# A change to a kernel

A Trainium2 kernel in Tile. Each change is traced through the code before it is run; then its result is given, and at the end why.

## The inputs

From the reference program:

~~~python
D_MODEL = 1024
BATCH = 1
SEQ = 512
DEPTH = 2
CHUNK = 64
Q_BLOCK = 128
P_DIM = 256
MLA_HEADS = 8
MLA_NOPE = 64
MLA_ROPE = 32
MLA_V = 64
Q_LORA = 256
KV_LORA = 256
ROPE_BASE = 10000.0
SB_HEADS = 8
SB_DIM = 64
FOX_HEADS = 16
FOX_DIM = 64
D_FF = ((-(-8 * D_MODEL // 3)) + 255) // 256 * 256
DEEPNORM_ALPHA = (2.0 * DEPTH) ** 0.25
DEEPNORM_BETA = (8.0 * DEPTH) ** -0.25
N_EVEN = (DEPTH + 1) // 2
N_ODD = DEPTH // 2
IN_A = Q_LORA + KV_LORA + MLA_ROPE
IN_B = 3 * SB_HEADS * SB_DIM
IN_C = 3 * FOX_HEADS * FOX_DIM + FOX_HEADS
MIX_A = MLA_HEADS * MLA_V + SB_HEADS * SB_DIM
MIX_C = FOX_HEADS * FOX_DIM
kernel_name = "hybrid_mla_stickbreak_fox_deepnorm"
_drawn_inputs = setup_inputs
def setup_inputs(seed: int = 0) -> dict:
    key = jax.random.key(seed)
    ks = iter(jax.random.split(key, 32))
    def dense(shape, fan_in, scale=1.0):
        return jax.random.normal(next(ks), shape, jnp.float32) * (fan_in ** -0.5) * scale
    def gain(shape):
        return 1.0 + 0.02 * jax.random.normal(next(ks), shape, jnp.float32)
    def bias(shape):
        return 0.02 * jax.random.normal(next(ks), shape, jnp.float32)
    return {
        "x": jax.random.normal(next(ks), (BATCH, SEQ, D_MODEL), jnp.float32),
        "p": jax.random.normal(next(ks), (DEPTH, BATCH, SEQ, P_DIM), jnp.float32),
        "a_w_in": dense((N_EVEN, D_MODEL, IN_A + IN_B), D_MODEL),
        "a_q_norm": gain((N_EVEN, Q_LORA)),
        "a_w_uq": dense((N_EVEN, Q_LORA, MLA_HEADS * (MLA_NOPE + MLA_ROPE)), Q_LORA),
        "a_kv_norm": gain((N_EVEN, KV_LORA)),
        "a_w_ukv": dense((N_EVEN, KV_LORA, MLA_HEADS * (MLA_NOPE + MLA_V)), KV_LORA),
        "a_w_out": dense((N_EVEN, MIX_A, D_MODEL), MIX_A, DEEPNORM_BETA),
        "c_w_in": dense((N_ODD, D_MODEL, IN_C), D_MODEL),
        "c_b_f": jax.random.uniform(next(ks), (N_ODD, FOX_HEADS), jnp.float32, 1.0, 4.0),
        "c_w_out": dense((N_ODD, MIX_C, D_MODEL), MIX_C, DEEPNORM_BETA),
        "ffn_w1": dense((DEPTH, D_MODEL, D_FF), D_MODEL),
        "ffn_w3": dense((DEPTH, D_MODEL, D_FF), D_MODEL),
        "ffn_w2": dense((DEPTH, D_FF, D_MODEL), D_FF, DEEPNORM_BETA),
        "ln1_g": gain((DEPTH, D_MODEL)),
        "ln1_b": bias((DEPTH, D_MODEL)),
        "ln2_g": gain((DEPTH, D_MODEL)),
        "ln2_b": bias((DEPTH, D_MODEL)),
        "ple_w_proj": dense((DEPTH, P_DIM, D_MODEL), P_DIM),
        "ple_w_gate": dense((DEPTH, D_MODEL, D_MODEL), D_MODEL),
        "ple_b_gate": bias((DEPTH, D_MODEL)),
    }
def setup_inputs(seed=0):
    import zlib
    import numpy as np
    out = dict(_drawn_inputs(seed))
    spreads = {}
    factors = {'a_q_norm': 8.0, 'a_kv_norm': 8.0, 'ple_b_gate': 8.0}
    for name, (base, spread) in spreads.items():
        noise = np.random.default_rng([zlib.crc32(name.encode()), seed]).standard_normal(out[name].shape)
        drawn = base * np.exp(spread * noise) if base else spread * noise
        out[name] = __import__('jax').numpy.asarray(drawn.astype(out[name].dtype))
    for name, factor in factors.items():
        out[name] = (out[name] * factor).astype(out[name].dtype)
    return out
~~~

## The kernel

This version passes the check below. Parts that the changes do not touch are left out, as marked.

~~~python
from contextlib import ExitStack
import concourse.bass as bass
import concourse.tile as tile
from concourse import mybir
from concourse._compat import with_exitstack
from concourse.masks import make_identity
F32 = mybir.dt.float32
F32R = mybir.dt.float32r
BF16 = mybir.dt.bfloat16
AF = mybir.ActivationFunctionType
ALU = mybir.AluOpType
AX = mybir.AxisListType
P = 128
LINE = 32
S = 512
NT = S // P
D = 1024
KT = D // P
DEPTH = 2
ALPHA = (2.0 * DEPTH) ** 0.25
LN_EPS = 1e-5
RMS_EPS = 1e-6
LAT = 256
NOPE = 64
ROPE = 32
HR = ROPE // 2
MLA_H = 8
MLA_SCALE = float((NOPE + ROPE) ** -0.5)
SB_H = 8
FOX_H = 16
HD = 64
QK_SCALE = HD ** -0.5
DFF = 2816
NEG = -1.0e30
SOFT_CAP = 60.0
QOFF = [0, 128, 384, 768]
WIDE = 1536
AHEAD = 0
@with_exitstack
def trunk(ctx: ExitStack, tc: tile.TileContext, a, out):
    nc = tc.nc
    def pool(name, bufs, **kw):
        return ctx.enter_context(tc.tile_pool(name=name, bufs=bufs, **kw))
    const = pool("const", 1)
    wpool = pool("w", 4)
    act = pool("act", 1)
    dram = pool("dram", 1, space=bass.MemoryType.DRAM)
    psum = pool("psum", 1, space=bass.MemoryType.PSUM)
    acts, dve, gps = nc.scalar, nc.vector, nc.gpsimd
    def temp(name, dtype=F32):
        return act.tile([P, S], dtype, tag="tmp", bufs=4, name=name)
    def wide(name, dtype=F32):
        return act.tile([P, WIDE], dtype, tag="pr", bufs=2, name=name)
    def spare(name, dtype=F32):
        return act.tile([P, D], dtype, tag="pl", bufs=4, name=name)
    def quad(name, dtype=F32R):
        return act.tile([P, 4, S], dtype, tag="qk", bufs=3, name=name)
    def row_tile(name, dtype=F32):
        return act.tile([P, D], dtype, tag="v", bufs=8, name=name)
    def small(n, name):
        return act.tile([P, n], F32, tag="small", bufs=12, name=name, padded_shape=[P, 16])
    def bank(tag, bufs):
        return lambda name: psum.tile([P, S], F32, tag=tag, bufs=bufs, name=name)
    ps_at, ps_o, ps_pq = bank("at", 4), bank("o", 2), bank("pq", 2)
    ident = const.tile([P, P], F32, name="ident")
    make_identity(nc, ident)
    identb = const.tile([P, P], BF16, name="identb")
    nc.gpsimd.tensor_copy(identb, ident)
    def mask_tile(name):
        t = const.tile([P, P], BF16, name=name)
        nc.gpsimd.memset(t, 0.0)
        return t
    mask_fox = mask_tile("mask_fox")
    nc.gpsimd.affine_select(mask_fox, mask_fox, [[-1, P]], ALU.is_ge, NEG, 0, 1)
    mask_sb = mask_tile("mask_sb")
    nc.gpsimd.affine_select(mask_sb, mask_sb, [[1, P]], ALU.is_gt, NEG, 0, -1)
    zeros = mask_tile("zeros")
    scratch = temp("scratch")
    nc.gpsimd.memset(scratch[:, 0:P], -1.0)
    neg_ones = const.tile([P, P], F32R, name="neg_ones")
    nc.vector.tensor_copy(neg_ones, scratch[:, 0:P])
    nc.gpsimd.affine_select(scratch[:, P:2 * P], scratch[:, 0:P], [[-1, P]], ALU.is_ge, 0.0, 0, 1)
    neg_tri = const.tile([P, P], F32R, name="neg_tri")
    nc.vector.tensor_copy(neg_tri, scratch[:, P:2 * P])
    minus_half = const.tile([P, LINE], F32, name="minus_half")[:, 0:1]
    nc.gpsimd.memset(minus_half, -0.5)
    xTh = const.tile([P, KT, S], F32R, name="xTh")
    xTl = const.tile([P, KT, S], F32R, name="xTl")
    x = [const.tile([P, D], F32, name=f"x{t}") for t in range(NT)]
    def split(hi, lo, src, scale=1.0, eng=None):
        if isinstance(scale, float) and scale == 1.0:
            nc.scalar.copy(hi, src)
            (eng or nc.vector).tensor_tensor(lo, src, hi.bitcast(F32), ALU.subtract)
        else:
            nc.scalar.mul(hi, src, scale)
            nc.vector.scalar_tensor_tensor(lo, src, scale, hi.bitcast(F32), ALU.mult, ALU.subtract)
    DENSE = (acts,), (dve, dve, gps)
    STICK = (acts, dve), (gps,)
    MLA = (acts, dve), (gps,)
    FOX = (acts,), (gps,)
    engines, count = [DENSE], [0]
    def wload(src, n, m):
        hi = wpool.tile([P, D], F32R, tag="hi", name="whi")
        lo = wpool.tile([P, D], F32R, tag="lo", name="wlo")
        for c in range(0, n * m, S):
            end = min(c + S, n * m)
            raw = wpool.tile([P, S], F32, tag="raw", bufs=3, name="wraw")[:, 0:end - c]
            nc.sync.dma_start(raw, src[:, c:end])
            count[0] += 1
            eng_hi, eng_lo = (v[count[0] % len(v)] for v in engines[0])
            (eng_hi.copy if eng_hi is acts else eng_hi.tensor_copy)(hi[:, c:end], raw)
            eng_lo.tensor_tensor(lo[:, c:end], raw, hi[:, c:end].bitcast(F32), ALU.subtract)
        return [t[:, 0:n * m].rearrange("p (n m) -> p n m", n=n) for t in (hi, lo)]
    def mm3(o, lhs, rhs, first, last):
        nc.tensor.matmul(o, lhsT=lhs[0], rhs=rhs[1], start=first, stop=False)
        nc.tensor.matmul(o, lhsT=lhs[0], rhs=rhs[0], start=False, stop=False)
        nc.tensor.matmul(o, lhsT=lhs[1], rhs=rhs[0], start=False, stop=last)
    def both(t, f):
        return (f(t[0]), f(t[1]))
    def row_piece(w, k):
        return wload(w[k * P:(k + 1) * P, :], 1, D)
    xT = (xTh, xTl)
    def blk(t):
        return slice(t * P, (t + 1) * P)
    def x_block(k, t):
        return both(xT, lambda v: v[:, k, blk(t)])
    def x_all(k):
        return both(xT, lambda v: v[:, k, :])
    def transpose_x(t, ps_of):
        for half in range(2):
            pt = ps_of("ps_xt").rearrange("p (k q) -> p k q", k=4)
            for k in range(4):
                nc.tensor.transpose(pt[:, k, :], x[t][:, blk(half * 4 + k)], ident)
            ks = slice(half * 4, half * 4 + 4)
            split(xTh[:, ks, blk(t)], xTl[:, ks, blk(t)], pt)
    def broadcast(t, vec):
        nc.gpsimd.dma_start(t, vec.rearrange("(o n) -> o n", o=1).broadcast_to([P, D]))
        return t
    def power(o, base, e):
        nc.gpsimd.tensor_tensor(o, base, e, ALU.pow)
    def layer_norm(t, sums, g, b):
        room = quad("ln", F32).rearrange("p (c h) s -> p c (h s)", c=2)
        xg, dump = room[:, 0], room[:, 1]
        neg_mean, ss, ve, rstd = (small(1, n) for n in ("neg_mean", "ss", "ve", "rstd"))
        nc.vector.tensor_scalar(neg_mean, sums[0], sums[1], -1.0 / D, ALU.add, ALU.mult)
        nc.scalar.activation(dump, x[t], AF.Square, bias=neg_mean, accum_out=ss)
        nc.vector.scalar_tensor_tensor(xg, x[t], neg_mean, g, ALU.add, ALU.mult)
        nc.gpsimd.tensor_scalar(ve, ss, 1.0 / D, LN_EPS, ALU.mult, ALU.add)
        power(rstd, ve, minus_half)
        cut = 768
        dve.scalar_tensor_tensor(x[t][:, :cut], xg[:, :cut], rstd, b[:, :cut], ALU.mult, ALU.add)
        acts.mul(x[t][:, cut:], xg[:, cut:], rstd)
        gps.tensor_tensor(x[t][:, cut:], x[t][:, cut:], b[:, cut:], ALU.add)
    def accumulate(t, half, ps, first, total=None):
        xs = x[t][:, half * S:(half + 1) * S]
        if first:
            nc.vector.scalar_tensor_tensor(xs, xs, ALPHA, ps, ALU.mult, ALU.add)
        elif total is not None:
            nc.vector.scalar_tensor_tensor(xs, xs, 1.0, ps, ALU.mult, ALU.add, accum_out=total)
        else:
            nc.vector.tensor_tensor(xs, xs, ps, ALU.add)
    def row_weights(w, rows):
        pieces = [row_piece(w, r) for r in rows]
        return lambda i, half: both(pieces[i], lambda v: v[:, 0, half * S:(half + 1) * S])
    def project_block(t, lhs, w, first, ps_of, sums=(None, None), halves=(0, 1)):
        n = len(lhs)
        for half in halves:
            ps = ps_of("ps_y")
            for i in range(n):
                mm3(ps, both(lhs[i], lambda v: v[:, blk(t)]), w(i, half), i == 0, i == n - 1)
            accumulate(t, half, ps, first, sums[half])
            yield 640 * n
    def store_values(ps):
        vt = row_tile("val", F32R)
        vv = vt.rearrange("p (h c d) -> p h c d", h=8, c=2)
        split(vv[:, :, 0], vv[:, :, 1], ps.rearrange("p (h d) -> p h d", h=8))
        return vt
    def store_part(vals, t, part, ps):
        if part % 2 == 0:
            vals[t, part // 2] = row_tile("val", F32R)
        vv = vals[t, part // 2].rearrange("p (h c d) -> p h c d", h=8, c=2)[:, 4 * (part % 2):4 * (part % 2) + 4]
        split(vv[:, :, 0], vv[:, :, 1], ps[:, 0:2 * P].rearrange("p (h d) -> p h d", h=4))
    def x_values(vals, part, src, ps_of, more=None):
        m = 2 * P + (more.shape[-1] if more is not None else 0)
        per = D // m
        pieces = [wload(src[:, k * m:min(k + per, KT) * m], min(per, KT - k), m) for k in range(0, KT, per)]
        yield 0
        for t in range(NT):
            ps = ps_of("ps_v")
            for k in range(KT):
                mm3(ps[:, 0:m], x_block(k, t), both(pieces[k // per], lambda v: v[:, k % per, :]), k == 0, k == KT - 1)
            if more is not None:
                nc.vector.tensor_copy(more[:, t, :], ps[:, 2 * P:m])
            store_part(vals, t, part, ps)
            yield 2560
    class Fill:
        def __init__(self):
            self.items, self.done, self.owed, self.primed = [], set(), 0.0, set()
        def add(self, name, gen, after=()):
            self.items.append((name, gen, set(after)))
        def step(self):
# ... lines 202 to 216 left out
        def run(self, ns):
            self.owed += ns
            while self.owed > 0:
                cost = self.step()
                if cost is None:
                    self.owed = 0
                    return
                self.owed -= cost
        def need(self, name):
            while name not in self.done:
                assert self.step() is not None, name
    def first_steps(gen, n):
        for _ in range(n):
            yield next(gen)
    def spread(emb):
        between, after = [2, 2, 2, 1], [0, 0, 0, 1]
        return [lambda t, n=n, end=end: [None for _ in zip(range(n[t]), emb)] if t < end else list(emb)
                for n, end in ((between, NT), (after, NT - 1))]
    low_keys = {}
    def project_qk(dst, hp, i, src, kind, twice):
        piece = wload(src, KT, P)
        yield 0
        if i == 0:
            dst[hp] = quad("qkT")
        else:
            low_keys[kind, hp] = act.tile([P, S], F32R, tag="pT", bufs=7, name="kl")
        t = dst[hp]
        ps = ps_pq("ps_qkT")
        for k in range(KT):
            mm3(ps, both(piece, lambda v: v[:, k, :]), x_all(k), k == 0, k == KT - 1)
            if k % 2 == 1:
                yield 1280
        for j in range(2):
            own, other = slice(j * HD, (j + 1) * HD), slice((1 - j) * HD, (2 - j) * HD)
            hi, dup = t[own, 2 * i + j, :], t[other, 2 * i + j, :]
            if i == 0:
                acts.mul(hi, ps[own], QK_SCALE)
                dve.scalar_tensor_tensor(dup, ps[own], QK_SCALE, hi.bitcast(F32), ALU.mult, ALU.subtract)
            else:
                acts.copy(hi, ps[own])
                if twice[j] is gps:
                    gps.tensor_copy(dup, hi.bitcast(F32))
                else:
                    (acts.copy if twice[j] is acts else dve.tensor_copy)(dup, ps[own])
                dve.tensor_tensor(low_keys[kind, hp][own], ps[own], hi.bitcast(F32), ALU.subtract)
    def qk_products(o, kind, hp, q, k, j, keys_first):
        own = slice(j * HD, (j + 1) * HD)
        (qt, qc, qs), (kt, kc, ks) = q, k
        passes = [(qt[own, qc, qs], low_keys[kind, hp][own, ks]), (qt[:, qc, qs], kt[:, kc, ks])]
        for n, (qa, ka) in enumerate(passes):
            lhsT, rhs = (ka, qa) if keys_first else (qa, ka)
            nc.tensor.matmul(o, lhsT=lhsT, rhs=rhs, start=n == 0, stop=False)
    def project_out(w_out, fours, outs, first):
        lhs = [outs[2 * c + i] for c in fours for i in range(2)]
        for half in range(2):
            pieces = [wload(w_out[half, c], 2, S) for c in fours]
            if half == 0:
                yield 0
            for t in range(NT):
                yield from project_block(t, lhs, lambda i, half: both(pieces[i // 2], lambda v: v[:, i % 2, :]),
                                         first, ps_pq, halves=(half,))
    def project_out_last(w_out, fours, outs, norm, between=lambda t: None, after=lambda t: None):
        pieces = [[wload(w_out[half, c], 2, S) for c in fours] for half in range(2)]
        lhs = [outs[2 * c + i] for c in fours for i in range(2)]
        finish_rows(lhs, lambda i, half: both(pieces[half][i // 2], lambda v: v[:, i % 2, :]), False, norm, between, after)
    def finish_rows(lhs, w, first, norm, between=lambda t: None, after=lambda t: None):
        g, b = norm
        tags = [ps_at, ps_at, ps_at, ps_at, ps_pq, ps_pq, ps_at, ps_at]
        for t in range(NT):
            sums = small(1, "sum0"), small(1, "sum1")
            for _ in project_block(t, lhs, w, first, lambda name: tags.pop(0)(name), sums):
                pass
            layer_norm(t, sums, g, b)
        for t in range(NT):
            between(t)
            transpose_x(t, ps_o)
            after(t)
    def finish_head(both_heads, j, o_ps):
        low = temp("o_low")[0:HD, :]
        nc.scalar.copy(low, o_ps[HD:P, :])
        nc.vector.tensor_tensor(both_heads[j * HD:(j + 1) * HD, :], o_ps[0:HD, :], low, ALU.add)
    def split_pair(both_heads, room=None):
        if room is None:
            o = act.tile([P, 2, S], F32R, tag="g", bufs=3, name="oT")
        else:
            o = room[0][:, 2 * room[1]:2 * room[1] + 2, :]
        split(o[:, 0, :], o[:, 1, :], both_heads)
        return o[:, 0, :], o[:, 1, :]
    def parts_of(src, n, eng=None):
        th, tl = (act.tile([P, S], F32R, tag="pT", bufs=7, name=name)[:, :n] for name in ("pth", "ptl"))
        split(th, tl, src, eng=eng)
        return th, tl
    def add_values(o_ps, kb, pt, val, h, first, last):
        th, tl = pt
        c = h * 2 * HD
        nc.tensor.matmul(o_ps[:, kb * P:], lhsT=val[:, c:c + 2 * HD], rhs=th, start=first, stop=False,
                         skip_group_check=True)
        nc.tensor.matmul(o_ps[0:HD, kb * P:], lhsT=val[:, c:c + HD], rhs=tl, start=False, stop=last,
                         skip_group_check=True)
    class Unit:
        pass
    def softmax_attention(n_pairs, head, mask, outs, fill, ns, kind, norm_engines, room):
        units = []
        for hp in range(n_pairs):
            for j in range(2):
                h = Unit()
                h.hp, h.j, h.pr = hp, j, None
                for i in range(NT):
# ... lines 325 to 328 left out
        def values(u):
            h = u.h
            if u.i == 0:
                h.o_ps = ps_o("ps_o")
            add_values(h.o_ps, u.i, u.pt, h.vals(u.i), h.vh, u.i == 0, u.i == NT - 1)
        def transposes(u):
            u.ps = ps_at("ps_t")
            for qb in range(u.i, NT):
                nc.tensor.transpose(u.ps[:, blk(qb - u.i)], u.h.pr[:, QOFF[qb] + u.i * P:QOFF[qb] + (u.i + 1) * P], ident)
        def scores(u):
            h, qb = u.h, u.i
            if qb == 0:
                h.scores, h.bias, h.vals, h.vh = head(h.hp, h.j)
                h.pr = wide("prob")
                h.sm = small(4, "sm")
            u.n = (qb + 1) * P
            u.s = ps_at("ps_s")
            h.scores(qb, u.s)
            if qb == NT - 1 and h.j == 1:
                fill.done.add(("scores" + "_" + kind, h.hp))
            if mask is not None:
                nc.tensor.matmul(u.s[:, u.n - P:u.n], lhsT=identb, rhs=mask, start=False, stop=True)
        def weights(u):
            h, qb, ps = u.h, u.i, u.s[:, :u.n]
            pq = h.pr[:, QOFF[qb]:QOFF[qb] + u.n]
            nb = small(1, "nb")
            if h.bias is None:
                nc.vector.tensor_reduce(nb, ps, AX.X, ALU.max, negate=True)
                src = ps
            else:
                mx = small(1, "mx")
                key_bias, row_bias = h.bias(qb)
                nc.vector.tensor_tensor_reduce(pq, ps, key_bias[:, :u.n], 1.0, NEG, ALU.add, ALU.max, mx)
                nc.vector.scalar_tensor_tensor(nb, mx, row_bias, row_bias, ALU.add, ALU.subtract, reverse1=True)
                src = pq
            nc.scalar.activation(pq, src, AF.Exp, bias=nb, accum_out=h.sm[:, qb:qb + 1])
        def normalise(u):
            h, qb = u.h, u.i
            pq = h.pr[:, QOFF[qb]:QOFF[qb] + u.n]
            rs = small(1, "rs")
            nc.vector.reciprocal(rs, h.sm[:, qb:qb + 1])
            if norm_engines[qb] is acts:
                acts.mul(pq, pq, rs)
            else:
                norm_engines[qb].tensor_scalar(pq, pq, rs, None, ALU.mult)
        def finish(h):
            if h.j == 0:
                pair_out[h.hp] = temp("o")
            finish_head(pair_out[h.hp], h.j, h.o_ps)
            if h.j == 1:
                outs[h.hp] = split_pair(pair_out.pop(h.hp), room.get(h.hp))
                fill.done.add(("out" + "_" + kind, h.hp))
        def at(i):
            return units[i] if 0 <= i < len(units) else None
        for s in range(len(units) + 7):
# ... lines 384 to 394 left out
            if w:
                normalise(w)
            if v and v.i == NT - 1:
                finish(v.h)
            fill.run(ns(s))
            yield
    def stick_attention(n_pairs, pair, vals, outs, fill, ns, kind, room):
        units = []
        for hp in range(n_pairs):
            for j in range(2):
                h = Unit()
                h.later = []
                for kb in range(NT - 1, -1, -1):
                    u = Unit()
                    u.h, u.hp, u.j, u.kb, u.n = h, hp, j, kb, S - kb * P
                    units.append(u)
        pair_out = {}
        def scores(u):
            if u.kb == NT - 1 and u.j == 0:
                pair_out["qk", u.hp] = pair(u.hp)
            qk = pair_out["qk", u.hp]
            u.z = ps_at("ps_z")
            qk_products(u.z[:, :u.n], "b", u.hp, (qk, u.j, slice(u.kb * P, S)), (qk, 2 + u.j, blk(u.kb)), u.j, True)
            nc.tensor.matmul(u.z[:, 0:P], lhsT=identb, rhs=mask_sb, start=False, stop=True)
            if u.kb == 0 and u.j == 1:
                fill.done.add(("scores" + "_" + kind, u.hp))
        def later(u):
            mms = [(neg_ones, v, u.n - n) for n, parts in u.h.later for v in parts]
            mms += [(neg_tri, u.sh, 0), (neg_tri, u.sl, 0)]
            u.h.later.append((u.n, (u.sh, u.sl)))
            for i, (w, rhs, c) in enumerate(mms):
                nc.tensor.matmul(u.z[:, c:u.n], lhsT=w, rhs=rhs, start=False, stop=i == len(mms) - 1,
                                 skip_group_check=True)
        def values(u):
            h = u.h
            if u.kb == NT - 1:
                h.o_ps = ps_o("ps_o")
                nc.tensor.matmul(h.o_ps, lhsT=zeros,
                                 rhs=zeros.rearrange("p (o m) -> p o m", o=1).broadcast_to([P, NT, P]),
                                 start=True, stop=False, skip_group_check=True)
            add_values(h.o_ps, u.kb, u.pt, vals[u.kb, 0], 2 * u.hp + u.j, False, u.kb == 0)
        def finish(u):
            if u.j == 0:
                pair_out[u.hp] = temp("o")
            finish_head(pair_out[u.hp], u.j, u.h.o_ps)
            if u.j == 1:
                outs[u.hp] = split_pair(pair_out.pop(u.hp), room.get(u.hp))
                fill.done.add(("out" + "_" + kind, u.hp))
        def at(i):
            return units[i] if 0 <= i < len(units) else None
        for i in range(-1, len(units) + 3):
            A, B, C = at(i + 1), at(i), at(i - 2)
# ... lines 447 to 452 left out
            if A:
                A.s = temp("sp")[:, :A.n]
                nc.vector.tensor_scalar(A.s, A.z[:, :A.n], SOFT_CAP, None, ALU.min)
                nc.scalar.activation(A.s, A.s, AF.Exp)
            if B:
                B.att = temp("att")[:, :B.n]
                nc.scalar.activation(B.att, B.z[:, :B.n], AF.Exp)
            if A:
                nc.scalar.activation(A.s, A.s, AF.Ln, bias=1.0)
            if B:
                B.pt = parts_of(B.att, B.n, gps)
            if A:
                nc.vector.tensor_tensor(A.s, A.z[:, :A.n], A.s, ALU.max)
                if A.kb == NT - 1:
                    A.h.room = wide("spp", F32R)
                if A.kb > 0:
                    c = 2 * QOFF[NT - 1 - A.kb]
                    A.sh, A.sl = A.h.room[:, c:c + A.n], A.h.room[:, c + A.n:c + 2 * A.n]
                else:
                    A.sh, A.sl = (act.tile([P, S], F32R, tag="pT", bufs=7, name=n) for n in ("sph", "spl"))
            if A:
                split(A.sh, A.sl, A.s, eng=dve if A.kb < 2 else gps)
            if C and C.kb == 0:
                finish(C)
            fill.run(ns(i))
            yield
    def embedding(i, e):
        ph, pl = [spare(n, F32R) for n in ("pTh", "pTl")]
        pT = [(ph[:, k * S:(k + 1) * S], pl[:, k * S:(k + 1) * S]) for k in range(2)]
        w = [row_piece(a["ple_w_proj"][i], k) for k in range(2)]
        yield 0
        for half in range(2):
            pin = temp("pin")
            nc.sync.dma_start(pin, a["pT"][i, half * P:(half + 1) * P, :])
            split(pT[half][0], pT[half][1], pin)
            yield 0
        for t in range(NT):
# ... lines 490 to 517 left out
        def rest():
            pieces[:] = [wload(w[1, c], 2, S) for c in range(4)]
            for t in range(NT):
                block(t, 1, 2 if i == DEPTH - 1 and t == NT - 1 else 1)
        return lambda t: block(t, 0), rest
    def swiglu(i, finish):
# ... lines 524 to 539 left out
        def down(f0, gs):
            w = row_weights(w2, [f0 + j for j in range(len(gs))])
            for t in range(NT):
                for _ in project_block(t, gs, w, f0 == 0, ps_pq):
                    pass
        waiting = None
        for f in range(0, nf, 2):
            group = quad("gT")
            gs = [(group[:, 2 * j, :], group[:, 2 * j + 1, :]) for j in range(2)]
            for j in range(2):
                up(f + j, gs[j], 2 if f + j == 0 else 1)
            if waiting is not None:
                down(*waiting)
            waiting = (f, gs)
        f0, gs = waiting
        finish(gs, row_weights(w2, [f0 + j for j in range(len(gs))]))
    def mixer_mla_sb(norm, e):
        w_out = a["a_w_out"]
        fill = Fill()
        outs_a, outs_b = {}, {}
        lat_room = []
        qr_dram = dram.tile([2, P, S], F32, name="qr_dram")
        kr_dram = dram.tile([ROPE, S], F32, name="kr_dram")
# ... lines 563 to 601 left out
            def transposes(t, cn):
                ps = ps_o("ps_lt")
                for f in range(2):
                    nc.tensor.transpose(ps[:, blk(f)], cn[:, blk(f)], ident)
                o = [v.rearrange("p (f s) -> p f s", f=2)[:, :, blk(t)] for v in (hi, lo)]
                split(*o, ps[:, 0:2 * P].rearrange("p (f s) -> p f s", f=2))
# ... lines 608 to 634 left out
        def rotary_queries():
            wr = wload(a["up_rope"], 4, P)
            yield 0
            rot, qr, t2 = (row_tile(n).rearrange("p (r s) -> p r s", r=2) for n in ("rot", "qr", "ro2"))
            nc.sync.dma_start(rot, a["rot_t"])
            xr = []
            for r in range(2):
                ps = ps_pq("ps_r")
                for k in range(2):
                    mm3(ps, both(wr, lambda v: v[:, 2 * k + r, :]), latT[0][k], k == 0, k == 1)
                xr.append(ps)
                yield 1280
            for r in range(2):
                for o, v, c in ((qr, xr[0], r), (t2, xr[1], 1 - r)):
                    nc.vector.scalar_tensor_tensor(o[:, r, :], v, MLA_SCALE, rot[:, c, :], ALU.mult, ALU.mult)
            for r in range(2):
                gps.tensor_tensor(qr[:, r, :], qr[:, r, :], t2[:, r, :], ALU.subtract if r == 0 else ALU.add)
                nc.sync.dma_start(qr_dram[r], qr[:, r, :])
        va, qk_a, qk_b = [], [], {}
        def mla_values():
            wv = wload(a["up_v"], 2, S)
            yield 0
            for t in range(NT):
                ps = ps_pq("ps_va")
                for k in range(2):
                    mm3(ps, both(latT[1][k], lambda v: v[:, blk(t)]), both(wv, lambda v: v[:, k, :]), k == 0, k == 1)
                va.append(store_values(ps))
                yield 1280
        def mla_qk(hp):
            w = wload(a["up_nope"][hp], 4, P)
            yield 0
            t = quad("qkA", F32)
            qk_a.append(t)
            nc.sync.dma_start(t[96:100, :, :], a["chunk_rows"])
            for r in range(2):
                nc.sync.dma_start(t[NOPE + r * HR:NOPE + (r + 1) * HR, 0:2, :],
                                    qr_dram[r, 2 * hp * HR:2 * (hp + 1) * HR].rearrange("(h i) s -> i h s", h=2))
            nc.sync.dma_start(t[NOPE:96, 2:4, :], kr_dram.rearrange("i (o s) -> i o s", o=1).broadcast_to([ROPE, 2, S]))
            for c in range(2):
                ps = ps_pq("ps_qk")
                for k in range(2):
                    mm3(ps, both(w, lambda v: v[:, 2 * c + k, :]), latT[c][k], k == 0, k == 1)
                scale = MLA_SCALE if c == 0 else 1.0
                nc.scalar.mul(t[0:NOPE, 2 * c, :], ps[0:NOPE, :], scale)
                acts.mul(t[0:NOPE, 2 * c + 1, :], ps[NOPE:P, :], scale)
                yield 1280
        def mla_head(hp, j):
            fill.need(("qa", hp))
            fill.need("va")
            qk = qk_a[hp]
            def scores(qb, ps):
                nc.tensor.matmul(ps[:, :(qb + 1) * P], lhsT=qk[0:100, j, blk(qb)], rhs=qk[0:100, 2 + j, 0:(qb + 1) * P],
                                 start=True, stop=True)
            return scores, None, lambda kb: va[kb], 2 * hp + j
        def sb_qk(hp):
            fill.need(("qb", hp, 1))
            if hp >= 2:
                fill.need("vb")
            return qk_b[hp]
        vb, w_vb = {}, a["w_vb"]
        banks = [ps_at("ps_v") for _ in range(NT)]
        for k in range(KT):
            if k % 2 == 0:
                piece = wload(w_vb[0, :, k * 2 * P:(k + 2) * 2 * P], 2, 2 * P)
                room = row_tile("xraw")
            raw = room[:, k % 2 * S:(k % 2 + 1) * S]
            nc.sync.dma_start(raw, a["xT"][k * P:(k + 1) * P, :])
            split(xTh[:, k, :], xTl[:, k, :], raw, eng=(dve, gps)[k % 2])
            for t in range(NT):
                mm3(banks[t][:, 0:2 * P], x_block(k, t), both(piece, lambda v: v[:, k % 2, :]), k == 0, k == KT - 1)
        for t in range(NT):
            store_part(vb, t, 0, banks[t])
        w_qk = a["w_qkb"]
        def add_qb(hp, after=()):
            for i in range(2):
                fill.add(("qb", hp, i), project_qk(qk_b, hp, i, w_qk[i, hp], "b", (dve, dve)), after)
        add_qb(0)
        add_qb(1)
        fill.add("vb", x_values(vb, 1, a["w_vb"][1], ps_pq))
        add_qb(2, [("scores_b", 0)])
        fill.add("lat0", latent(0))
        add_qb(3, [("scores_b", 1)])
        fill.add("lat1", latent(1))
        fill.add("rope", rotary_queries())
        fill.add("va", mla_values())
        fill.add(("qa", 0), mla_qk(0), ["rope"])
        fill.add(("qa", 1), mla_qk(1), [("scores_b", 3)])
        fill.add(("qa", 2), mla_qk(2), [("scores_a", 0)])
        fill.add(("qa", 3), mla_qk(3), [("scores_a", 1)])
        emb = embedding(0, e)
        for n, c in enumerate((2, 3, 0)):
            outs_done = [("out_b", 2 * c - 4 + i) if c >= 2 else ("out_a", 2 * c + i) for i in range(2)]
            fill.add(("o", n), project_out(w_out, [c], Both(outs_a, outs_b), n == 0), outs_done)
        fill.add("emb", first_steps(emb, 2), [("scores_a", 2)])
        fill.need(("qb", 0, 1))
        for t in range(NT):
            tc.keep_in_program_order(nc.sync.dma_start(x[t], a["x"][0, blk(t), :]))
        engines[0] = STICK
        sticks = stick_attention(4, sb_qk, vb, outs_b, fill, lambda i: 2600, "b", {3: (xTh, 0)})
        for _ in range(34):
            next(sticks, None)
        engines[0] = MLA
        for _ in softmax_attention(4, mla_head, None, outs_a, fill, lambda s: 200, "a",
                                   [dve, dve, acts, dve],
                                   {0: (xTh, 1), 1: (xTh, 2), 2: (xTh, 3), 3: (xTl, 0)}):
            next(sticks, None)
        while fill.step() is not None:
            pass
        engines[0] = DENSE
        project_out_last(w_out, [1], Both(outs_a, outs_b), norm(), *spread(emb))
    def mixer_fox(norm, e):
        w_out = a["c_w_out"]
        fill = Fill()
        outs, qk = {}, {}
        vf = {}
        fn = const.tile([P, NT, FOX_H], F32, name="fn")
        for _ in x_values(vf, 0, a["w_vf0"], ps_at, fn):
            pass
        bf = const.tile([P, LINE], F32, name="bf")[0:FOX_H, 0:1]
        nc.gpsimd.dma_start(bf, a["c_b_f"][0].rearrange("(n o) -> n o", o=1))
        ps = ps_pq("ps_f")[0:FOX_H, :]
        for t in range(NT):
            nc.tensor.transpose(ps[:, blk(t)], fn[:, t, :], ident)
        u, lf = (temp(n)[0:FOX_H, :] for n in ("fu", "lf"))
        nc.vector.tensor_scalar(u, ps, bf, -1.0, ALU.add, ALU.mult)
        nc.vector.tensor_scalar(lf, u, SOFT_CAP, None, ALU.min)
        nc.scalar.activation(lf, lf, AF.Exp)
        nc.scalar.activation(lf, lf, AF.Ln, bias=1.0)
        nc.vector.tensor_tensor(lf, u, lf, ALU.max)
        ndT, ones = (temp(n)[0:FOX_H, :] for n in ("ndT", "ones"))
        nc.gpsimd.memset(ones, 1.0)
        nc.vector.tensor_tensor_scan(ndT, ones, lf, 0.0, ALU.mult, ALU.add)
        nd_dram = dram.tile([FOX_H // 2, D], F32, name="nd_dram")
        nc.gpsimd.dma_start(nd_dram.rearrange("a (b s) -> (a b) s", b=2), ndT)
        for hp in range(8):
            for i in range(2):
                fill.add(("q", hp, i), project_qk(qk, hp, i, a["w_qkf"][i, hp], "f", (acts, gps)),
                         [("scores_f", hp - 2)] if hp >= 2 else [])
            if hp in (1, 3, 4):
                n = (1, 3, 4).index(hp) + 1
                fill.add(("v", n), x_values(vf, n, a["w_vf"][n], ps_pq))
            if hp == 7:
                emb = embedding(1, e)
                fill.add("emb", first_steps(emb, 2), [("out_f", 6)])
            for n in range(3):
                if hp == (7, 7, 7)[n]:
# ... lines 781 to 784 left out
        for t in range(NT):
            nc.tensor.transpose(dps[:, t * FOX_H:(t + 1) * FOX_H], ndT[:, blk(t)], ident[0:FOX_H, 0:FOX_H])
        nc.vector.tensor_scalar(dn, dps[:, 0:NT * FOX_H].rearrange("p (t h) -> p t h", t=NT), -1.0, None, ALU.mult)
        biases = {}
        engines[0] = FOX
        def key_bias(hp):
            if hp not in biases and hp < FOX_H // 2:
                biases[hp] = spare("kbias")
                nc.gpsimd.dma_start(biases[hp], nd_dram[hp:hp + 1, :].broadcast_to([P, D]))
            return biases.get(hp)
        def fox_head(hp, j):
            fill.need(("q", hp, 1))
            if hp >= 2:
                fill.need(("v", hp // 2))
            kb = key_bias(hp)[:, j * S:(j + 1) * S]
            key_bias(hp + 1)
            t = qk[hp]
            def scores(qb, ps):
                n = (qb + 1) * P
                qk_products(ps[:, :n], "f", hp, (t, j, blk(qb)), (t, 2 + j, slice(0, n)), j, False)
            h = 2 * hp + j
            return scores, lambda qb: (kb, dn[:, qb, h:h + 1]), lambda kb: vf[kb, h // 8], h % 8
        for _ in softmax_attention(8, fox_head, mask_fox, outs, fill, lambda s: 1800, "f",
                                   [gps, gps, dve, dve], {5: (xTh, 0), 6: (xTh, 1), 7: (xTh, 2)}):
            pass
        while fill.step() is not None:
            pass
        engines[0] = DENSE
        project_out_last(w_out, [3], outs, norm(), *spread(emb))
    nc.scalar.preload_act_table_set("natural_log_exp_and_others")
    for i in range(DEPTH):
        def norm_params(gname, bname):
            return [broadcast(spare(n), a[n][i]) for n in (gname, bname)]
        e = []
        mixer = mixer_mla_sb if i % 2 == 0 else mixer_fox
        mixer(lambda: norm_params("ln1_g", "ln1_b"), e)
        def done(t, half):
            if i < DEPTH - 1 and half == 1 and t > 0:
                transpose_x(t - 1, ps_o)
                if t == NT - 1:
                    transpose_x(t, ps_o)
        def finish(gs, w):
            first_half, rest = gate(i, e, a["w_gate"][i], done)
            finish_rows(gs, w, False, norm_params("ln2_g", "ln2_b"), after=first_half)
            rest()
        swiglu(i, finish)
class Both:
    def __init__(self, first, second):
        self.first, self.second = first, second
    def __getitem__(self, k):
        return self.first[k] if k < 4 else self.second[k - 4]
_INS = ["x", "p", "a_w_in", "a_q_norm", "a_w_uq", "a_kv_norm", "a_w_ukv", "a_w_out", "c_w_in", "c_b_f", "c_w_out",
        "ffn_w1", "ffn_w3", "ffn_w2", "ln1_g", "ln1_b", "ln2_g", "ln2_b", "ple_w_proj", "ple_w_gate", "ple_b_gate"]
def _rotary_tables(np):
    f = np.float32
    inv = f(1.0) / (f(10000.0) ** (np.arange(0, ROPE, 2, dtype=f) / f(ROPE)))
    ang = np.arange(S, dtype=f)[:, None] * inv[None, :].astype(f)
    cs = np.stack([np.cos(ang), np.sin(ang)]).astype(f)
    rot_t = np.ascontiguousarray(np.tile(cs.transpose(2, 0, 1), (MLA_H, 1, 1)))
    rot_n = np.ascontiguousarray(cs.reshape(2, NT, P, HR).transpose(2, 1, 0, 3).reshape(P, NT, ROPE))
    return {"rot_t": rot_t, "rot_n": rot_n}
def _chunk_rows(np):
    rows = np.zeros((NT, 4, NT, 2, 64), np.float32)
    for t in range(NT):
        rows[t, 0:2, t, 0] = NEG
        rows[t, 2:4, t, 1] = 1.0
    return {"chunk_rows": rows.reshape(NT, 4, S)}
def _laid_out(np, given):
    def columns(w, m):
        k, n = w.shape[0] // P, w.shape[1] // m
        return w.reshape(k, P, n, m).transpose(2, 1, 0, 3).reshape(n, P, k * m)
    def row_pairs(w):
        return w.reshape(4, 2, P, S).transpose(0, 2, 1, 3).reshape(4, P, 2 * S)
    def halves(w):
        return np.stack([row_pairs(w[:, h * S:(h + 1) * S]) for h in range(2)])
# ... lines 860 to 868 left out
    first = np.concatenate([w[:, 2 * D:2 * D + 2 * P], w[:, 3 * D:]], axis=1)
# ... lines 870 to 884 left out
def kernel(**inputs):
# ... lines 886 to 896 left out
    for n, v in given.items():
        arrays[f"in_{n}_dram"] = v
        aps[n] = nc.dram_tensor(f"in_{n}_dram", v.shape, mybir.dt.from_np(v.dtype), kind="ExternalInput").ap()
    aps["w_lat"] = [aps["w_lat0"], aps["w_lat1"]]
    shape = given["x"].shape
    o = nc.dram_tensor("out_0_dram", shape, F32, kind="ExternalOutput").ap()
# ... lines 903 to 907 left out
~~~

## The check

Each version is built for the chip and then run in the instruction-level simulator with its race detector on. The run must end, and the outputs must be finite and agree with the reference within bounds. A version can fail by a data race, a semaphore race, a deadlock, NaN or inf, wrong values, a read of memory that it has not written, or a refusal by the build. The simulator fills memory that was never written with NaN and refuses most reads of bytes that still belong to an earlier tile. Tile gives a tile its slot at its first write; tiles of one tag take their slots in the order in which the code first writes them, while other ready work may be reordered; a deadlock over slots is found when the kernel is built. The race detector takes semaphore waits and drains, with what follows from them, as order. Queue order serves between TensorE's matmuls and transposes, except in the row-tile case below; on another engine it does not order a compute instruction's write after an earlier compute instruction's read, whatever the distance. It also counts as data races, when nothing orders them, two engines on one PSUM bank and 32-partition quadrant, reads included; two matmuls from different row tiles of one tiling mode into one bank and quadrant; and two Pool instructions in which different Q7 cores both read or both write the same 16 partitions, the cores being counted from each operand's start partition. A wait on an engine's compute instruction covers its earlier compute instructions. Most reads of SBUF or PSUM bytes last written under another tensor's name are refused, padding included.

## Change 1, to the kernel above

~~~diff
--- before.py
+++ after.py
@@ -64,16 +64,17 @@
     ps_at, ps_o, ps_pq = bank("at", 4), bank("o", 2), bank("pq", 2)
     ident = const.tile([P, P], F32, name="ident")
     make_identity(nc, ident)
-    identb = const.tile([P, P], BF16, name="identb")
-    nc.gpsimd.tensor_copy(identb, ident)
-    def mask_tile(name):
-        t = const.tile([P, P], BF16, name=name)
-        nc.gpsimd.memset(t, 0.0)
+    identr = ident.bitcast(F32R)
+    def mask_tile(name, *select):
+        raw = temp("scratch")[:, 0:P]
+        nc.gpsimd.memset(raw, 0.0)
+        if select:
+            nc.gpsimd.affine_select(raw, raw, *select)
+        t = const.tile([P, P], F32R, name=name)
+        nc.vector.tensor_copy(t, raw)
         return t
-    mask_fox = mask_tile("mask_fox")
-    nc.gpsimd.affine_select(mask_fox, mask_fox, [[-1, P]], ALU.is_ge, NEG, 0, 1)
-    mask_sb = mask_tile("mask_sb")
-    nc.gpsimd.affine_select(mask_sb, mask_sb, [[1, P]], ALU.is_gt, NEG, 0, -1)
+    mask_fox = mask_tile("mask_fox", [[-1, P]], ALU.is_ge, NEG, 0, 1)
+    mask_sb = mask_tile("mask_sb", [[1, P]], ALU.is_gt, NEG, 0, -1)
     zeros = mask_tile("zeros")
     scratch = temp("scratch")
     nc.gpsimd.memset(scratch[:, 0:P], -1.0)
@@ -101,7 +102,7 @@
     engines, count = [DENSE], [0]
     def wload(src, n, m):
         hi = wpool.tile([P, D], F32R, tag="hi", name="whi")
-        lo = wpool.tile([P, D], F32R, tag="lo", name="wlo")
+        lo = wpool.tile([P, D], F32R, tag="lo", bufs=3, name="wlo")
         for c in range(0, n * m, S):
             end = min(c + S, n * m)
             raw = wpool.tile([P, S], F32, tag="raw", bufs=3, name="wraw")[:, 0:end - c]
@@ -239,7 +240,7 @@
         if i == 0:
             dst[hp] = quad("qkT")
         else:
-            low_keys[kind, hp] = act.tile([P, S], F32R, tag="pT", bufs=7, name="kl")
+            low_keys[kind, hp] = [act.tile([P, S], F32R, tag="pT", bufs=8, name="kl") for _ in range(2)]
         t = dst[hp]
         ps = ps_pq("ps_qkT")
         for k in range(KT):
@@ -258,11 +259,15 @@
                     gps.tensor_copy(dup, hi.bitcast(F32))
                 else:
                     (acts.copy if twice[j] is acts else dve.tensor_copy)(dup, ps[own])
-                dve.tensor_tensor(low_keys[kind, hp][own], ps[own], hi.bitcast(F32), ALU.subtract)
+                low = low_keys[kind, hp][j]
+                dve.tensor_tensor(low[own], ps[own], hi.bitcast(F32), ALU.subtract)
+                if twice[j] is gps:
+                    gps.tensor_copy(low[other], low[own].bitcast(F32))
+                else:
+                    acts.copy(low[other], low[own].bitcast(F32))
     def qk_products(o, kind, hp, q, k, j, keys_first):
-        own = slice(j * HD, (j + 1) * HD)
         (qt, qc, qs), (kt, kc, ks) = q, k
-        passes = [(qt[own, qc, qs], low_keys[kind, hp][own, ks]), (qt[:, qc, qs], kt[:, kc, ks])]
+        passes = [(qt[:, qc, qs], low_keys[kind, hp][j][:, ks]), (qt[:, qc, qs], kt[:, kc, ks])]
         for n, (qa, ka) in enumerate(passes):
             lhsT, rhs = (ka, qa) if keys_first else (qa, ka)
             nc.tensor.matmul(o, lhsT=lhsT, rhs=rhs, start=n == 0, stop=False)
@@ -303,16 +308,14 @@
         split(o[:, 0, :], o[:, 1, :], both_heads)
         return o[:, 0, :], o[:, 1, :]
     def parts_of(src, n, eng=None):
-        th, tl = (act.tile([P, S], F32R, tag="pT", bufs=7, name=name)[:, :n] for name in ("pth", "ptl"))
+        th, tl = (act.tile([P, S], F32R, tag="pT", bufs=8, name=name)[:, :n] for name in ("pth", "ptl"))
         split(th, tl, src, eng=eng)
         return th, tl
     def add_values(o_ps, kb, pt, val, h, first, last):
-        th, tl = pt
         c = h * 2 * HD
-        nc.tensor.matmul(o_ps[:, kb * P:], lhsT=val[:, c:c + 2 * HD], rhs=th, start=first, stop=False,
-                         skip_group_check=True)
-        nc.tensor.matmul(o_ps[0:HD, kb * P:], lhsT=val[:, c:c + HD], rhs=tl, start=False, stop=last,
-                         skip_group_check=True)
+        for n, t in enumerate(pt):
+            nc.tensor.matmul(o_ps[:, kb * P:], lhsT=val[:, c:c + 2 * HD], rhs=t, start=first and n == 0,
+                             stop=last and n == 1, skip_group_check=True)
     class Unit:
         pass
     def softmax_attention(n_pairs, head, mask, outs, fill, ns, kind, norm_engines, room):
@@ -347,7 +350,7 @@
             if qb == NT - 1 and h.j == 1:
                 fill.done.add(("scores" + "_" + kind, h.hp))
             if mask is not None:
-                nc.tensor.matmul(u.s[:, u.n - P:u.n], lhsT=identb, rhs=mask, start=False, stop=True)
+                nc.tensor.matmul(u.s[:, u.n - P:u.n], lhsT=identr, rhs=mask, start=False, stop=True)
         def weights(u):
             h, qb, ps = u.h, u.i, u.s[:, :u.n]
             pq = h.pr[:, QOFF[qb]:QOFF[qb] + u.n]
@@ -415,7 +418,7 @@
             qk = pair_out["qk", u.hp]
             u.z = ps_at("ps_z")
             qk_products(u.z[:, :u.n], "b", u.hp, (qk, u.j, slice(u.kb * P, S)), (qk, 2 + u.j, blk(u.kb)), u.j, True)
-            nc.tensor.matmul(u.z[:, 0:P], lhsT=identb, rhs=mask_sb, start=False, stop=True)
+            nc.tensor.matmul(u.z[:, 0:P], lhsT=identr, rhs=mask_sb, start=False, stop=True)
             if u.kb == 0 and u.j == 1:
                 fill.done.add(("scores" + "_" + kind, u.hp))
         def later(u):
@@ -469,7 +472,7 @@
                     c = 2 * QOFF[NT - 1 - A.kb]
                     A.sh, A.sl = A.h.room[:, c:c + A.n], A.h.room[:, c + A.n:c + 2 * A.n]
                 else:
-                    A.sh, A.sl = (act.tile([P, S], F32R, tag="pT", bufs=7, name=n) for n in ("sph", "spl"))
+                    A.sh, A.sl = (act.tile([P, S], F32R, tag="pT", bufs=8, name=n) for n in ("sph", "spl"))
             if A:
                 split(A.sh, A.sl, A.s, eng=dve if A.kb < 2 else gps)
             if C and C.kb == 0:
~~~

### Trace

1. The hunks, in order.
- Constants: `identb` (BF16 copy) is removed. `identr = ident.bitcast(F32R)` is a view of the F32 tile `ident`. `mask_tile` builds in a "tmp" tile on GpSimd, then VectorE copies into an F32R const tile; this covers `mask_fox`, `mask_sb` and `zeros`.
- `wload`: tag "lo" goes from the pool's 4 slots to `bufs=3`.
- `project_qk`: two `kl` tiles per pair instead of one; tag "pT" goes from 7 to 8.
- `project_qk` tail: `low[own]` is written by VectorE and copied to `low[other]` by GpSimd or ScalarE.
- `qk_products`: the first pass contracts over 128 partitions instead of 64.
- `parts_of`: bufs 8. `add_values`: both matmuls use 128 columns of `val` and all 128 partitions of `o_ps`.
- Two mask matmuls take `lhsT=identr`.
- `sph`, `spl`: bufs 8.

2. Space per partition. "lo" loses one [P,1024] slot: −4096 B. "pT" gains one [P,512] slot: +2048 B. Three masks grow from 256 to 512 B: +768 B. `identb` goes: −256 B. The net is −1536 B, so SBUF fits. PSUM stays at 4+2+2 banks.

3. Masks. Each `raw` is fully written by `memset` before `affine_select` and the copy. Four "tmp" tiles are taken (three masks, then `scratch`) against `bufs=4`, and each mask's tile is released after its VectorE copy. Each GpSimd instruction reads and writes the same tile from partition 0, so every core keeps its own 16 partitions. `zeros` as F32R with a broadcast `rhs` still writes 4×128 = 512 columns of zeros into one bank.

4. Is `identr` a legal matmul operand? The mask matmul is `lhsT=identr, rhs=mask_sb`, both typed F32R. The bytes of `ident` are written by `make_identity(nc, ident)` on a tile declared F32, so the producer writes plain float32. Every other F32R matmul operand in the printed code has a producer whose output is typed F32R: `neg_ones` and `neg_tri` are staged in `scratch` and copied by `nc.vector.tensor_copy` into F32R tiles, `split` writes F32R `hi` and `lo`, and the new `mask_tile` makes the same copy. Every printed bitcast goes from F32R to F32; this is the only one in the other direction. The Trainium skill, "DMA: Bandwidth & Descriptors", treats a float32r destination as a cast, so writing float32r is a conversion step. Whether the build refuses an F32-written tile consumed as F32R, the Trainium skill does not say. The values 0 and 1 are exact either way, so the numbers are safe. A refusal remains possible but does not follow from printed lines.

5. Arithmetic of the new passes. For queries, `t[own, j]` is q_hi and `t[other, j]` is q_lo. `low` holds k_lo on both halves, so pass 0 gives q_hi·k_lo + q_lo·k_lo. Pass 1 is unchanged, and the added term is the missing fourth product. In `add_values`, columns `c:c+128` hold V_hi then V_lo. The second matmul adds V_hi·tl on partitions 0–63 and V_lo·tl on 64–127, and `finish_head` sums the halves. The bits over those columns are set by the first matmul or the `zeros` matmul, so both accumulate. Both halves of each `low` are written before the read at `[:, ks]`.

6. The new copies. For kind "b", `twice = (dve, dve)`, so ScalarE copies SBUF to SBUF behind Tile's wait on the subtraction. For kind "f", `twice = (acts, gps)`. At j=1 GpSimd issues `tensor_copy(dup, hi)`, reading partitions 64–127 and writing 0–63, then `tensor_copy(low[other], low[own])`, also reading 64–127 and writing 0–63. With cores counted from each operand's start partition, core 0 reads 64–79 and writes 0–15 in both, so the same cores touch the same partitions. The j=1 copy of the next pair has the same shape. Against full-tile GpSimd work the shifted pattern matches the existing `dup` copy and adds one more such instruction; this is a small race risk.

7. Tag "lo" with 3 slots: does any code hold four weight pieces until all four are written?
- `x_values` in `mixer_mla_sb`: m=256, per=4, two pieces. Fits.
- `x_values(vf, 0, ..., fn)`: m=256+16=272, per=1024//272=3, k=0,3,6, three pieces. All three slots are held, which fits exactly.
- `project_out_last` with `fours=[1]` or `[3]`: 2×1 pieces. `down`: two pieces. `embedding`: two pieces, held from `first_steps(emb, 2)` until the remaining steps, which `spread` runs in `between` and `after`.
- At `project_out_last`, the embedding's two `w` pieces are loaded at the first `next`, then two output pieces follow: four live pieces. The embedding's matmuls come in program order after the `project_block` loop. With 3 slots the piece for half=1 needs a slot. The half=0 piece is read again by t=1..3, after t=0 half=1 in the code, and the embedding pieces are read later still.
- `rest()` in `gate`: `pieces[:] = [wload(w[1, c], 2, S) for c in range(4)]` loads four pieces, each one "hi" and one "lo" tile of 1024 columns, before `block(t, 1, ...)` runs for t=0..3.

8. Following `rest()`. The body of `block` is left out. The printed lines load the four pieces once, outside the loop over t, and `w[1, c]` has the `halves` layout: four row pairs of the contraction over D=1024. Each `block` call therefore needs all four for one output, and each piece is needed for all four t. The fourth "lo" tile needs a slot at its first write, and a slot frees only when a piece's last reader, in block t=3, has run. Reordering of ready work could avoid the cycle only by running the first three pieces' matmuls of later blocks early, holding one PSUM bank per t; which bank tag `block` uses is not printed. With a two-slot tag this cannot complete. The pool's value of 4 matches exactly this count of four pieces.

9. Reordering in the `project_out_last` case. Running all half=0 groups first would free one piece, but the banks come from `tags`, first written in code order: t=0 half 1 takes the second "at" tile, ahead of t=1 half 0 taking the third. So t=1 half 0 cannot pass t=0 half 1, which waits for the fourth "lo" slot. The embedding's later matmuls could free a slot only if their PSUM and output tiles are obtainable early; those lines are left out, and if they use "at" or "pq" they queue behind the blocked tiles (`ps_pq` first appears at t=2). In `rest()`, same-tag order permits opening several groups only up to the tag's slot count.

10. Tag "pT" with 8 slots. Up to two pairs of keys are live: four `kl` tiles instead of two. The rest of the demand (`pth`, `ptl` for units in flight, plus `sph`, `spl`) had 5 slots and now has 4 at the peak. In the stick loop, B and the two earlier units awaiting `values` at `at(i - 2)` hold 4 to 6 tiles. This is a second place where the slots may close a cycle; the order lines are left out.

11. Weighing. Values, space and initialisation close. Two candidates remain, both at build. The slot shortage rests on printed lines: four pieces live against `bufs=3` in two places, and a tighter "pT" count besides. The F32R view rests on builder behaviour that is not documented, and if such a check fires as the matmul is traced it would come earlier. Slot allocation happens at scheduling, before any back-end verification. The forecast is a deadlock over slots, found when the kernel is built, with a refusal over `identr` second.

Verdict before the run: it deadlocks (chance of passing: 10 in 100).

### Result

The version deadlocked.

~~~text
DeadlockException: Deadlock detected!
Tile wlo_3083 (needed by I-3087, InstTensorTensor from kernel.py::113) is waiting for a slot of tag 'lo' of pool 'w' (bufs=3); all of that tag's slots are held by wlo_3045, wlo_3055, wlo_3073.
Tile wraw_3351 (needed by I-3352, InstDMACopy from kernel.py::109) is waiting for a slot of tag 'raw' of pool 'w' (bufs=3); all of that tag's slots are held by wraw_3084, wraw_3088, wraw_3347.
Tile whi_3345 (needed by I-3349, InstTensorCopy from kernel.py::112) is waiting for a slot of tag 'hi' of pool 'w' (bufs=4); all of that tag's slots are held by whi_3044, whi_3054, whi_3072, whi_3082.
Tile bgate_5913 (needed by I-5914, InstDMACopy from kernel.py::138) is waiting for a slot of tag 'pl' of pool 'act' (bufs=4); all of that tag's slots are held by ln1_b_3070, ln1_g_3068, pTh_3042, pTl_3043.
If the tiles on a line above must be live at the same time, raise bufs= for their tag or give some of them another tag.
  line 906, in kernel: with tile.TileContext(nc, schedule_with_timeline_sim=True) as tc:
~~~

## Trying a fix

Steps 7 and 9 found it: `wlo_3045` and `wlo_3055` fit the embedding's `w`, `wlo_3073` the first output piece, `wlo_3083` the second; `ln1_g_3068` and `pTh_3042` mark `project_out_last`. "lo" needs its fourth slot; halving "raw" pays the space.

~~~diff
--- before.py
+++ after.py
@@ -103,8 +103,8 @@
     def wload(src, n, m):
         hi = wpool.tile([P, D], F32R, tag="hi", name="whi")
-        lo = wpool.tile([P, D], F32R, tag="lo", bufs=3, name="wlo")
-        for c in range(0, n * m, S):
-            end = min(c + S, n * m)
-            raw = wpool.tile([P, S], F32, tag="raw", bufs=3, name="wraw")[:, 0:end - c]
+        lo = wpool.tile([P, D], F32R, tag="lo", name="wlo")
+        for c in range(0, n * m, 2 * P):
+            end = min(c + 2 * P, n * m)
+            raw = wpool.tile([P, 2 * P], F32, tag="raw", bufs=3, name="wraw")[:, 0:end - c]
             nc.sync.dma_start(raw, src[:, c:end])
             count[0] += 1
~~~

Four "lo" slots match four "hi" slots, so the second output piece and the four in `rest()` fit. Space: +4096 B for "lo", −3072 B for three 256-column "raw" slots; with the change's −1536 B, 512 B below the original. Chunks still cover every column. Hidden until now may be a refusal of `identr`, written as F32, a Pool race in the shifted copies, or a shortage of "pT". Chance of passing: 57 in 100.

The patched version was refused by the build.

~~~text
DOES NOT COMPILE: [INTERNAL_ERROR] [NCC_INLA001] Unhandled exception with message: === BIR verification failed ===
Reason: Instruction output is consumed by FP32r matmult I-398 but is not rounded to FP32r
Instruction: I-71
Opcode: TensorScalarAffineSelect
Instruction Source: (TensorScalarAffineSelect: I-71)Source Kernel "kernel:"File "concourse/masks.py",line 199
Output index: 0
Argument AP:
Access Pattern: [[128,128],[1,128]]
Offset: 0
Memory Location: {ident_69}@SB<0,16512>(128x512)#Internal DebugInfo: <ident_69||[128, 128]>
[cut]
~~~

### A second try, on top of the first

The first fault is gone: no slot deadlock is reported, and the build now refuses what it hid, the candidate step 4 left open. The message, cut after its first frames, says that I-71, a `TensorScalarAffineSelect` from `make_identity`, writes `ident_69`, which FP32r matmul I-398 consumes without its being rounded to FP32r. The change's `identr = ident.bitcast(F32R)` only relabels bytes written as F32; both mask matmuls take it as `lhsT`. That 0 and 1 are exact does not matter: the producer's output type counts. `neg_ones`, `neg_tri` and `mask_tile` already copy into F32R tiles, so `identr` needs the same copy. `ident` must stay F32 for the transposes. No other printed bitcast goes from F32 to F32R, and the new `low` copies write F32R tiles.

~~~diff
--- before.py
+++ after.py
@@ -65,5 +65,6 @@
     ident = const.tile([P, P], F32, name="ident")
     make_identity(nc, ident)
-    identr = ident.bitcast(F32R)
+    identr = const.tile([P, P], F32R, name="identr")
+    nc.vector.tensor_copy(identr, ident)
     def mask_tile(name, *select):
         raw = temp("scratch")[:, 0:P]
~~~

VectorE now writes `identr` through an F32R output, the form that `neg_ones` has, so both mask matmuls read a rounded operand. The tile costs 512 B, which takes up exactly the 512 B the first patch left, so the total equals the original kernel's. Tile orders the copy after `make_identity`. Still open are races in the simulator, chiefly the Pool copies that shift partitions from 64–127 to 0–63. Chance of passing: 76 in 100.

The patched version passed the check.

The pass confirms that the slot wait and the refusal are both gone, in the simulator and not on a chip. The patch cures both faults and keeps the change except `bufs=3` on "lo" and the bitcast of `ident`, which becomes a copy. It also gives up half of the staging room: "raw" holds 768 columns instead of 1536. The halving frees only 3072 of the 4096 B that "lo" takes; the change's own saving of 1536 B covers the rest.

## Why change 1 failed

By the check's slot rule, a tile takes its slot at its first write, and tiles of one tag are first written in code order. The kernel's four "lo" slots protected `project_out_last` before the change. The second rule, as the build's message puts it, is that the output of an instruction such as `TensorScalarAffineSelect`, when an FP32r matmul consumes it, must be rounded to FP32r; a bitcast rounds nothing. `identb`, a BF16 copy, kept the mask matmuls outside that rule.

On a chip. The build stops while the instructions are being ordered, so no program exists and nothing reaches a chip.

The trace in hindsight. Steps 7 and 9 decided it: four live "lo" pieces at `project_out_last`, with the "at" order blocking the release of `wlo_3073`. What keeps the embedding's two pieces from being released earlier lies in left-out lines; the message shows only that they are held.

The cycle over "pT" that step 10 feared did not appear: the patched version passes with 8 slots, and the race risk of step 6 did not show either.

Step 4 named a real second fault. Its "The values 0 and 1 are exact either way" holds, but does not decide the build: the refusal came at verification, after the slots were settled, as the order in step 11 allowed. Step 8 (`rest()`) rested on the left-out `block`, and the first run's message does not show it.

To carry over. When `bufs` of a tag is lowered, count the tiles of that tag live at once at every call site, including tiles a paused generator still holds. Then check whether same-tag write order, such as PSUM bank tags, stops the earlier tiles from being released. When a matmul operand becomes F32R, check that its producer writes F32R; a bitcast does not round.
